# A change to a kernel

A Trainium2 kernel in raw Bass. Each change is traced through the code before it is run; then its result is given, and at the end why.

## The inputs

From the reference program:

~~~python
D_MODEL = 1024
BATCH = 1
SEQ = 256
DEPTH = 2
N_A = DEPTH // 2
N_B = DEPTH - N_A
M_HEADS = 4
M_DQK = 128
M_DV = D_MODEL // M_HEADS
M_CHUNK = 64
M_SPLITS = [M_HEADS * M_DQK, 2 * M_HEADS * M_DQK, 2 * M_HEADS * M_DQK + M_HEADS * M_DV,
            2 * M_HEADS * M_DQK + 2 * M_HEADS * M_DV, 2 * M_HEADS * M_DQK + 2 * M_HEADS * M_DV + M_HEADS]
M_IN = 2 * M_HEADS * M_DQK + 2 * M_HEADS * M_DV + 2 * M_HEADS
A_HEADS = 8
A_DH = D_MODEL // A_HEADS
ROT_DIM = A_DH // 4
ROPE_THETA = 500000.0
MOBA_BLOCK = 256
MOBA_TOPK = 3
Q_BLOCK = 128
D_FF = 2816
CONV_W = 3
EPS = 1e-6
D_CONV = 512
CONV_WIDTH = 31
N_HEADS = 8
D_HEAD_OUT = 64
D_ATTN = N_HEADS * D_HEAD_OUT
D_MIX = D_CONV + D_ATTN
Q_LORA = 256
KV_LORA = 128
N_IDX_HEADS = 8
D_IDX = 64
TOPK_MAX = 256
N_BUCKETS = 32
MAX_DISTANCE = 128
SPLIT_SIZES = (D_CONV, D_CONV, D_CONV, Q_LORA, KV_LORA, D_IDX, N_IDX_HEADS, D_ATTN)
D_IN_PROJ = sum(SPLIT_SIZES)
_drawn_inputs = setup_inputs
def setup_inputs(seed=0):
    out = dict(first_inputs(seed))
    for name, value in second_inputs(seed + 1).items():
        if name != "x":
            out[name + "_2"] = value
    return out
def setup_inputs(seed=0):
    import zlib
    import numpy as np
    out = dict(_drawn_inputs(seed))
    spreads = {}
    factors = {'kv_norm': 3.752,
     'k_norm': 4.663,
     'b_norm': 5.331,
     'b_q_norm': 4.8,
     'f_conv_b': 2.697,
     'conv_b_2': 3.037,
     'conv_ln_b_2': 4.277,
     'conv_ln_g_2': 2.87,
     'q_norm_g_2': 3.891,
     'kv_norm_g_2': 4.371,
     'g_post_2': 2.717}
    for name, (base, spread) in spreads.items():
        noise = np.random.default_rng([zlib.crc32(name.encode()), seed]).standard_normal(out[name].shape)
        drawn = base * np.exp(spread * noise) if base else spread * noise
        out[name] = __import__('jax').numpy.asarray(drawn.astype(out[name].dtype))
    for name, factor in factors.items():
        out[name] = (out[name] * factor).astype(out[name].dtype)
    return out
~~~

## The kernel

This version passes the check below. Parts that the changes do not touch are left out, as marked.

~~~python
from contextlib import ExitStack
import numpy as np
import concourse.bass as bass
from concourse import mybir
F32 = mybir.dt.float32
ALU = mybir.AluOpType
ACT = mybir.ActivationFunctionType
AX = mybir.AxisListType
P = 128
T = 256
TB = T // P
D = 1024
DC = D // P
EPS = 1e-6
# ... lines 15 to 20 left out
DEPTH = 2
# ... lines 22 to 42 left out
NCOL = -(-_n // P) * P
# ... lines 44 to 92 left out
def model(nc, I, out):
    with ExitStack() as ctx:
# ... lines 95 to 97 left out
        def S(name):
            if name not in sems:
                sems[name] = ctx.enter_context(nc.semaphore(name))
            return sems[name]
# ... lines 102 to 104 left out
        hT = sb("hT", [P, DC, T])
# ... lines 106 to 108 left out
        cols = sb("cols", [P, NCOL])
# ... lines 110 to 115 left out
        sml = sb("sml", [P, 192])
        mod = sb("mod", [P, DEPTH, 24])
        cact = sb("cact", [P, 8])
        pb = [ctx.enter_context(nc.psum_tensor(f"bank{i}", [P, 512], F32)) for i in range(8)]
        def W(a, b):
            return work[:, a:b]
        def pc(name, w, at=0):
# ... lines 123 to 128 left out
        ident = pc("ident", P)
# ... lines 130 to 132 left out
        m_v = three(W(2048, 4096), TB)
        m_o = three(W(4096, 6144), DC)
        m_num = three(W(6144, 8192), DC)
        m_gw = W(8192, 8704).rearrange("p (k n) -> p k n", k=DC)
        m_e = [W(8704 + 384 * i, 9088 + 384 * i) for i in range(2)]
        m_pt = [W(9472 + 384 * i, 9856 + 384 * i) for i in range(2)]
        m_y = xg
# ... lines 140 to 145 stand in the diff
        a_norm_cols = sml[:, 181:189]
        a_xq = three(W(0, 2048), DC)
        a_qT = three(W(0, 2048), 8)
        a_kt, a_qt = three(W(2048, 4096), TB), three(W(4096, 6144), TB)
        a_v = three(W(6144, 8192), TB)
# ... lines 151 to 153 left out
        a_rot = [W(10240 + 256 * i, 10496 + 256 * i).rearrange("p (b h d) -> p b h d", b=TB, h=8)
# ... lines 155 to 172 left out
        y_rows = x_rows
# ... lines 174 to 191 left out
        b_kvt = three(W(1792, 2048), TB)
# ... lines 193 to 198 left out
        b_sg = three(W(9348, 9860), 2)
        b_oT = three(W(10240, 12288), 8)
# ... lines 201 to 206 stand in the diff
        diag = three(ms[:, 0:T], TB)
        def cut(w, c, n=256):
# ... lines 209 to 219 left out
        def slot(n):
            return ring[:, place(n), :]
# ... lines 222 to 225 left out
        x_s = ring[:, 3, :].rearrange("p (k n) -> p k n", k=DC)
        t_x = [sq[:, 2 * i:2 * i + 2, :].rearrange("p a b -> p (a b)").rearrange("p (k n) -> p k n", k=4)
# ... lines 228 to 233 stand in the diff
        loads += [[(slot8(n), cut(I["b_w_q"][0], 256 * (n - 20)))] for n in range(20, 24)]
        loads += [[(slot8(n), cut(I["w_kv"], D + 256 * (n - 24)))] for n in range(24, 28)]
        loads += [[(slot8(n), cut(I["b_w_o"][0], 256 * (n - 28)))] for n in range(28, 32)]
        O_VAL, O_GATE, O_GC, O_CQ, O_KV, O_GA = 0, 512, 1024, 1536, 1792, 1992
        for l in range(DEPTH):
# ... lines 239 to 255 left out
        ring_count, before = [], []
# ... lines 257 to 263 left out
        def product(eng, n):
            eng.wait_ge(S("product"), n + 1)
        MIX_BANK = ((6, 7), (4, 5))
        X, CQ, KV, MEAN, VAR, OUT = range(6)
        def sums(l, i):
            return 4 + 4 * l + (0, 1, None, 2, 3)[i] + 1
        def sums_on_pe(l, i):
            return 4 + 5 * l + i + 1
# ... lines 272 to 278 stand in the diff
            def load(n):
                if before[n] is not None:
                    product(sp, before[n])
                for dst, src in loads[n]:
                    sp.dma_start(dst, src).then_inc(S(f"ring{place(n)}"), 16)
            def load_up(f, i, par, first=False):
                up = I["f_w_up"][f].rearrange("(k p) n -> p k n", p=P)
                if not first:
                    sp.wait_ge(S("up_done"), FF_STEPS * f + i - 1)
                for j, c in enumerate((i * 256, D_FF + i * 256)):
                    sp.dma_start(fring[:, par, j, :].rearrange("p (k n) -> p k n", k=8),
                                 up[:, :, bass.ds(c, 256)]).then_inc(S(f"f_up{par}"), 16)
            def load_down(f, i, par, first=False):
                down = I["f_w_down"][f].rearrange("(k p) n -> p k n", p=P)
                if not first:
                    sp.wait_ge(S("down_done"), FF_STEPS * f + i - 1)
                sp.dma_start(fring[:, par, 2, :].rearrange("p (k n) -> p k n", k=2),
                             down[:, bass.ds(2 * i, 2), :]).then_inc(S(f"f_down{par}"), 16)
            def load_ada(l, k):
                src = I["w_ada_2"][l].rearrange("(k p) n -> p k n", p=P)
                for half in range(2):
                    sp.wait_ge(S("ada_free"), 2 * (8 * l + k) + half + 1)
                    sp.dma_start(f_ada[:, half, :].unsqueeze(1),
                                 src[:, bass.ds(k, 1), 1536 * half:1536 * half + 1536])\
                        .then_inc(S(f"ada{half}"), 16)
            def ffn_loads(f):
                sp.wait_ge(S("up_done"), FF_STEPS * f + 1)
# ... lines 306 to 312 left out
            sp.wait_ge(S("x_in"), 32)
            for n in range(RING):
                if n == 2:
                    sp.wait_ge(S("param_in"), 16 * len(PIECES))
# ... lines 317 to 322 left out
            sp.wait_ge(S("rows_out"), 16)
            row = 3 * P + 1
            sp.dma_start(bass.AP(skewed, 0, [[row, P], [P * row, 8], [1, 3 * P]]),
                         bass.AP(scratch, 0, [[0, P], [3 * P, 8], [1, 3 * P]])).then_inc(S("bias_skewed"), 16)
            ffn_loads(0)
            sp.wait_ge(S("up_done"), FF_STEPS)
# ... lines 329 to 336 left out
            sp.wait_ge(S("up_done"), 2 * FF_STEPS)
            for n in range(36, 40):
                load(n)
            sp.wait_ge(S("bias_skewed"), 16)
            for dst, at, wide in ((biasT[:, :, 0:P], 2 * P - 1, P), (biasT[:, :, P:DIAG], P - 1, T)):
                sp.dma_start(dst, bass.AP(skewed, at, [[3 * P, P], [P * row, 8], [1, wide]])).then_inc(S("bias_in"), 16)
            sp.wait_ge(S("down_done"), 2 * FF_STEPS)
            for l in range(DEPTH):
                if l > 0:
                    sp.wait_ge(S("uv_done"), 3 * l)
                sp.dma_start(w_qidx, I["w_qidx_2"][l].rearrange("(k p) n -> p k n", p=P))\
                    .then_inc(S("small_in"), 16)
# ... lines 349 to 359 stand in the diff
            nc.gpsimd.memset(ones[:, :], 1.0).then_inc(S("ones_set"), 1)
            nc.gpsimd.memset(sml[:, 180:181], EPS).then_inc(S("ones_set"), 1)
# ... lines 362 to 364 left out
        def _(act):
            done = [0]
            def link(ins):
                done[0] = done[0] + 1
                ins.then_inc(S("act_step"), 1)
# ... lines 370 to 375 left out
            def guess(nn, tmp, dst):
                if nn >= 1:
                    act.wait_ge(S("rstd_done"), nn)
                nc.scalar.activation(dst, tmp, ACT.Exp, scale=-0.5).then_inc(S("guess_done"), 1)
            roots_of_ms = [0]
            def root_of_ms(nn, src, tmp, dst):
                roots_of_ms[0] += 1
                act.wait_ge(S("ms_done"), roots_of_ms[0])
                if nn >= 1:
                    act.wait_ge(S("rstd_done"), nn)
                after(link(nc.scalar.activation(tmp, src, ACT.Ln)))
                guess(nn, tmp, dst)
            def root(nn, sums_done, logs_done, bank, size, at=0):
                act.wait_ge(S("ss_done"), sums_done)
                if nn >= 1:
                    act.wait_ge(S("rstd_done"), nn)
# ... lines 392 to 395 left out
            def squares(k):
                tables(LN_EXP)
                for m in range(4):
                    act.wait_ge(S("h_ready"), 4 * k + m + 1)
                    nc.scalar.activation(sq[:, 2 * m:2 * m + 2, :], hT[:, 2 * m:2 * m + 2, :],
                                         ACT.Square).then_inc(S("sq_done"), 1)
            act.dma_start(ident, I["consts"][:, 0:P]).then_inc(S("ident_in"), 16)
# ... lines 403 to 434 left out
            nc.scalar.activation(cols[:, 0:512], pb[4][:, :], ACT.Copy).then_inc(S("cols_done"), 1)
# ... lines 436 to 448 left out
            for s in range(4):
# ... lines 450 to 452 left out
                for b in range(TB):
                    nc.scalar.activation(m_v[:, b, 256 * s:256 * s + 256], pb[(6 + s) % 8][:, 256 * b:256 * b + 256],
                                         ACT.Copy, scale=rcol[:, b:b + 1]).then_inc(S("m_v_out"), 1)
# ... lines 456 to 467 left out
            def numer(h):
                act.wait_ge(S("m_num_done"), h + 1)
                bank = pb[h % 2][:, :].rearrange("p (a b) -> p a b", a=2)
                nc.scalar.activation(m_num[:, 2 * h:2 * h + 2, :], bank, ACT.Copy).then_inc(S("m_num_out"), 1)
# ... lines 472 to 486 left out
            def ffn(f):
                def step(g, i, par, plain=False):
                    if not plain:
                        for c in range(2):
                            act.wait_ge(S("up_three"), 2 * (g - 1 - f) + c + 1)
                            nc.scalar.activation(f_p1[c], pb[4 + 2 * c][:, 0:P], ACT.Copy).then_inc(S("p1_out"), 1)
# ... lines 493 to 520 left out
            def rows_out(s):
                product(act, 16 + s)
                dst = (a_kt, a_qt, a_v)[s // 4]
                for b in range(TB):
                    c = 256 * (s % 4)
                    nc.scalar.activation(dst[:, b, c:c + 256], pb[banks[s]][:, 256 * b:256 * b + 256],
                                         ACT.Copy, scale=rcol[:, b:b + 1]).then_inc(S("tok_out"), 1)
# ... lines 528 to 546 left out
            for i, dst in ((0, a_kT), (1, a_qT)):
                for m in range(4):
                    act.wait_ge(S("a_turned"), 4 * i + m + 1)
                    nc.scalar.activation(dst[:, 2 * m:2 * m + 2, :],
                                         three(pb[(5, 6, 7, 0, 1, 2, 3, 4)[4 * i + m]][:, :], 2),
                                         ACT.Copy, scale=sml[:, 128 + i:129 + i]).then_inc(S("turn_out"), 1)
# ... lines 553 to 583 left out
            def attend(l):
                tables(LN_EXP)
                for n in range(10):
                    if 1 <= n < 9:
                        h = 8 * (1 + l) + n - 1
                        act.wait_ge(S("recip_done"), 8 * l + n)
                        for b, (x, y) in enumerate(((0, P), (P, DIAG))):
                            at = 144 + 2 * ((n - 1) % 2) + b
                            ins = nc.scalar.activation(p_sb[(n - 1) % 2][:, x:y], p_sb[(n - 1) % 2][:, x:y], ACT.Copy,
                                                       scale=sml[:, at:at + 1])
                        ins.then_inc(S("p_ready"), 1)
# ... lines 595 to 618 left out
            def layer(l):
                tables(LN_EXP)
                for m in range(4):
                    act.wait_ge(S("h_ready"), 4 * (4 + l) + m + 1)
                    nc.scalar.activation(xr[:, 2 * m + 1, 0:T], hT[:, 2 * m + 1, :], ACT.Copy,
                                         scale=gains[l][0][:, 2 * m + 1:2 * m + 2]).then_inc(S("xr_odd"), 1)
                    nc.scalar.activation(sq[:, 2 * m:2 * m + 2, :], hT[:, 2 * m:2 * m + 2, :],
                                         ACT.Square).then_inc(S("sq_done"), 1)
                root(root_no(l, X), sums_on_pe(l, X), logs(l, X), pb[7][:, 0:T], D)
                def shift(k):
                    act.wait_ge(S("xn_done"), 8 * l + k + 1)
                    nc.scalar.activation(xg[:, k, :], xg[:, k, :], ACT.Identity, bias=mod[:, l, k:k + 1])\
                        .then_inc(S("xs_done"), 1)
                def tap0(c):
                    act.wait_ge(S("glu_done"), 4 * l + c + 1)
                    if l > 0:
                        act.wait_ge(S("yn_done"), l)
# ... lines 636 to 641 stand in the diff
                    nc.scalar.activation(b_sg[:, c, :], b_gv[:, 2 * c, 0:T], ACT.Sigmoid,
                                         bias=b_gv[:, 2 * c, T:T + 1]).then_inc(S("glu_gate"), 1)
                    if c == 0:
                        shift(0)
                        shift(1)
                    tap0(c)
# ... lines 648 to 653 stand in the diff
                nc.scalar.activation(sq[:, 0:2, :], bank, ACT.Square).then_inc(S("cq_out"), 1)
                nc.scalar.activation(b_cq, bank, ACT.Copy).then_inc(S("cq_out"), 1)
                root(root_no(l, CQ), sums_on_pe(l, CQ), logs(l, CQ), pb[6][:, 0:T], 256)
                product(act, 35 + 16 * l)
                nc.scalar.activation(sq[:, 2, :], pb[5][:, 0:T], ACT.Square).then_inc(S("cq_out"), 1)
                nc.scalar.activation(b_kv, pb[5][:, 0:T], ACT.Copy).then_inc(S("cq_out"), 1)
                nc.scalar.activation(b_kidx[0:64, :], pb[5][0:64, T:2 * T], ACT.Copy).then_inc(S("cq_out"), 1)
                nc.scalar.activation(widx_row[64:72, :], pb[5][64:72, T:2 * T], ACT.Copy)\
# ... lines 662 to 664 left out
                root(root_no(l, KV), sums_on_pe(l, KV), logs(l, KV), pb[6][:, 0:T], 128, at=T)
# ... lines 666 to 679 left out
                nc.scalar.activation(b_kvt, three(pb[5][:, 0:T], 2), ACT.Copy).then_inc(S("kvt_out"), 1)
# ... lines 681 to 691 left out
                for m in range(2):
                    product(act, 39 + 16 * l + m)
# ... lines 694 to 698 left out
                root(root_no(l, VAR), sums_on_pe(l, VAR), logs(l, VAR), pb[3][:, 0:T], D_CONV)
# ... lines 700 to 702 left out
                    nc.scalar.activation(b_z[:, c, :], b_z[:, c, :], ACT.Silu,
                                         bias=col("conv_ln_b_2", 4 * l + c)).then_inc(S("zs_done"), 1)
# ... lines 705 to 712 stand in the diff
                            product(act, 45 + 16 * l + 2 * j)
                        bank = pb[MIX_BANK[j][b]][:, :]
# ... lines 715 to 730 stand in the diff
            def feat(n, bank, x, w=None, nk=DC, chunks=2, at=0, x_ready=None, last_of_slot=True):
                w = slot8(n) if w is None else w
                arrived(pe, n)
                for c in range(chunks):
                    for k in range(nk):
                        if c == 0 and x_ready is not None:
                            x_ready(k)
                        last = mm(bank[:, T * c:T * (c + 1)], w[:, k, at + P * c:at + P * (c + 1)], x[:, k, :],
                                  start=(k == 0), stop=(k == nk - 1))
                return last.then_inc(S("product"), 1) if last_of_slot else last
            def token(n, bank, x, x_ready=None):
# ... lines 742 to 748 left out
                last.then_inc(S("product"), 1)
            def ss(n, bank, src=None):
                pe.wait_ge(S("sum_done"), n)
                mm(bank, ones[:, 0:P], sq[:, 0, :] if src is None else src, start=True, stop=True).then_inc(S("ss_done"), 1)
# ... lines 753 to 767 left out
            nc.tensor.transpose(pb[7][:, 0:8], a_norm_rows, ident[0:8, 0:8]).then_inc(S("a_norm_turned"), 1)
# ... lines 769 to 788 left out
            pe.wait_ge(S("rstd_done"), 1)
# ... lines 790 to 856 left out
            pe.wait_ge(S("rstd_done"), 2)
# ... lines 858 to 980 left out
            pe.wait_ge(S("rstd_done"), 4)
# ... lines 982 to 1005 left out
            def values(n):
                if n < 8:
                    i, b, half = n // 4, n // 2 % 2, n % 2
# ... lines 1009 to 1017 left out
                    if n % 4 == 3:
                        last.then_inc(S("product"), 1)
# ... lines 1020 to 1026 left out
                    pe.wait_ge(S("o_out"), 8)
                feat(28 + m, pb[m], a_oT)
            ffn(1, 3)
# ... lines 1030 to 1035 stand in the diff
                    for c in range(2):
                        if i == 1:
                            pe.wait_ge(S("glu_done"), 4 * l + c + 1)
                        for k in range(DC):
                            if i == 0 and c == 0:
# ... lines 1041 to 1052 stand in the diff
                            last = mm(pb[1 + 2 * c][:, 0:wide], slot8(load + 1)[:, k, P * c:P * (c + 1)], x[:, k, :],
                                      start=(k == 0), stop=(k == DC - 1))
                        last.then_inc(S("gate_half" if c == 0 else "product"), 1)
                def kv_sum():
                    pe.wait_ge(S("cq_out"), 6 * l + 6)
                    pe.wait_ge(S("cqn_done"), l + 1)
                    mm(pb[6][:, 0:T], ones[:, 0:P], sq[:, 2, :], start=True, stop=True).then_inc(S("ss_done"), 1)
                    for b in range(TB):
                        last = nc.tensor.transpose(pb[4][:, 8 * b:8 * b + 8], widx_row[64:72, P * b:P * (b + 1)],
                                                   ident[64:72, 64:72])
                    last.then_inc(S("wcol_turned"), 1)
# ... lines 1064 to 1069 stand in the diff
                    for k in range(DC):
# ... lines 1071 to 1076 stand in the diff
                arrived(pe, n + 6)
                pe.wait_ge(S("small_in"), 32 * (l + 1))
                w_uq = slot(n + 6).rearrange("p (k n) -> p k n", k=2)
# ... lines 1080 to 1086 left out
                for b in range(TB):
                    last = nc.tensor.transpose(pb[5][:, P * b:P * (b + 1)], b_kvn[:, P * b:P * (b + 1)], ident)
# ... lines 1089 to 1115 left out
                def conv_gates(i):
                    m, c, half = i // 4, i // 2 % 2, i % 2
# ... lines 1118 to 1126 left out
                    if i % 4 == 3:
                        last.then_inc(S("product"), 1)
                def mix(j, b, k0, k1):
                    bank = pb[MIX_BANK[j][b]]
                    for m in range(2):
                        load = n + 12 + 2 * j + m
                        if k0 == 4 and b == 0:
                            arrived(pe, load)
                        for k in range(k0, k1):
                            last = mm(bank[:, T * m:T * (m + 1)], y2[:, k, P * b:P * (b + 1)],
                                      slot8(load)[:, k, :], start=(m == 0 and k == 4),
                                      stop=(k == 3), skip_group_check=True)
                        if k0 <= 2 and k1 == 4 and b == 1:
                            last.then_inc(S("product"), 1)
                    if k1 == 4 and b == 0:
                        last.then_inc(S("mix_done"), 1)
# ... lines 1143 to 1195 left out
                mix(1, 1, 4, 7)
                pe.wait_ge(S("y2_attn"), 3 * l + 3)
                mix(0, 0, 7, 8)
                mix(0, 1, 7, 8)
                mix(1, 0, 7, 8)
                mix(1, 1, 7, 8)
                w_pw2 = slot(n + 11).rearrange("p (k n) -> p k n", k=CC)
                feat(n + 11, pb[0], b_z, w=w_pw2, nk=CC, at=0, last_of_slot=False,
                     x_ready=lambda k: pe.wait_ge(S("zs_done"), CC * l + k + 1)).then_inc(S("pw2_first"), 1)
                feat(n + 11, pb[1], b_z, w=w_pw2, nk=CC, at=256)
                pe.wait_ge(S("y2_conv"), 2 * l + 1)
# ... lines 1207 to 1236 stand in the diff
            done = [0, 0]
            def link(ins):
                ins.then_inc(S("dve_step"), 1)
# ... lines 1240 to 1243 left out
            def then(ins):
                after(link(ins))
            def mean_square(logs_done, bank, dst, size):
                dve.wait_ge(S("ln_done"), logs_done)
                then(v.tensor_scalar(dst, bank, -0.5 / size, -0.5 * EPS, ALU.mult, ALU.add))
            def newton(nn, a, y, t, by=None):
                dve.wait_ge(S("guess_done"), nn + 1)
                then(v.tensor_tensor(t, y, a, ALU.mult))
                then(v.tensor_tensor(t, t, y, ALU.mult))
                if by is not None:
                    then(v.tensor_tensor(y, y, by, ALU.mult))
                v.scalar_tensor_tensor(y, t, 1.5, y, ALU.add, ALU.mult).then_inc(S("rstd_done"), 1)
                dve.wait_ge(S("rstd_done"), nn + 1)
            def fold(x, n, last):
# ... lines 1258 to 1260 left out
                v.tensor_tensor(x[:, 0, :], x[:, 0, :], x[:, 1, :], ALU.add).then_inc(S(last), 1)
            def gained(k, dst, name, sem, at=0, pairs=range(4)):
                for c in range(2 * pairs[0], 2 * pairs[-1] + 2):
                    if c % 2 == 0:
                        dve.wait_ge(S("h_ready"), 4 * k + c // 2 + 1)
                    v.tensor_scalar(dst[:, c, :], hT[:, c, :], col(name, at + c), None, ALU.mult)\
                        .then_inc(S(sem), 1)
            def fold_pairs(sem, base):
# ... lines 1269 to 1271 left out
                v.tensor_tensor(sq[:, 0, :], sq[:, 0, :], sq[:, 1, :], ALU.add).then_inc(S("sum_done"), 1)
# ... lines 1273 to 1283 left out
            def add_pair(m, bank):
                x = hT[:, 2 * m:2 * m + 2, :]
                v.tensor_tensor(x, x, three(bank[:, :], 2), ALU.add).then_inc(S("h_ready"), 1)
            for m in range(4):
                dve.wait_ge(S("x_turned"), m + 1)
                v.tensor_copy(hT[:, 2 * m:2 * m + 2, :], three(pb[m][:, :], 2)).then_inc(S("h_ready"), 1)
# ... lines 1290 to 1327 left out
            def m_decay(h):
# ... lines 1329 to 1334 left out
                v.tensor_tensor(e[:, T:DIAG], src[:, P:T], pc("mask_st", P), ALU.add).then_inc(S("m_tmp"), 1)
# ... lines 1336 to 1341 left out
            for h in range(M_HEADS):
# ... lines 1343 to 1354 left out
                v.tensor_tensor(x[:, 0, :], x[:, 0, :], x[:, 1, :], ALU.add).then_inc(S("m_sqs"), 1)
# ... lines 1356 to 1364 left out
            v.tensor_scalar(rows[0:4, 5, :], r0, 1.0 / M_DV, EPS, ALU.mult, ALU.add).then_inc(S("ms_done"), 1)
            a, y, t = rows[0:4, 5, :], rows[0:4, 7, :], rows[0:4, 2, :]
            dve.wait_ge(S("ms_done"), 1)
            dve.wait_ge(S("guess_done"), 2)
# ... lines 1369 to 1371 left out
            for h in range(M_HEADS):
# ... lines 1373 to 1379 left out
                for i in range(2):
                    c = 2 * h + i
                    ins = v.scalar_tensor_tensor(m_y[:, c, :], m_num[:, c, :], col("a_h_norm", c), m_o[:, c, :],
                                                 ALU.mult, ALU.mult)
                ins.then_inc(S("m_y_done"), 1)
# ... lines 1385 to 1390 left out
            def modulation(l, m0, m1):
# ... lines 1392 to 1400 left out
                then(v.tensor_tensor(mod[:, l, :], mod[:, l, :], cols[:, a:a + 24], ALU.add))
            def raw(l, m):
                dve.wait_ge(S("h_ready"), 4 * (4 + l) + m + 1)
                v.tensor_scalar(xr[:, 2 * m, 0:T], hT[:, 2 * m, :], gains[l][0][:, 2 * m:2 * m + 1], None, ALU.mult)\
                    .then_inc(S("xr_even"), 1)
            def layer_gains(l):
                gp, gq = gains[l]
# ... lines 1408 to 1414 stand in the diff
                mean_square(nth + 1, pb[0][:, 0:T], ms[:, 0:T], D)
                newton(nn, ms[:, 0:T], rbc, nwt[:, 0:T])
                for c in range(DC):
                    ins = v.scalar_tensor_tensor(x_s[:, c, :], hT[:, c, :], col("f_norm", DC * f + c), rbc,
                                                 ALU.mult, ALU.mult)
                ins.then_inc(S("x_s_ready"), 1)
# ... lines 1421 to 1427 left out
                def plain_out(g):
                    dve.wait_ge(S("up_done"), g + 1)
                    for q in range(2):
                        ins = v.tensor_tensor(f_u[:, q, :, 2:2 + T], three(pb[6 + q][:, :], 2), rbc2, ALU.mult)
                    ins.then_inc(S("u_ready"), 1)
                def products_out(g):
                    for c in range(2):
# ... lines 1435 to 1448 left out
                        ins = v.tensor_tensor(f_u[:, 1, c, 2 + P:2 + T], f_u43[c][:, 1, :], two[:, 0:P], ALU.add)
                    ins.then_inc(S("u_ready"), 1)
                def step(g, i, par, ada=None, plain=False, turn=None):
# ... lines 1452 to 1458 left out
                    for tap in (1, 2):
                        marks = [] if tap == 1 else marks
                        new = []
                        for q in (1, 0):
                            for c in range(2):
# ... lines 1464 to 1468 left out
                                ins = v.scalar_tensor_tensor(f_t[q][:, c, :], f_u[:, q, c, tap:tap + T],
                                                             col(f"f_conv_w{f}", 44 * tap + n), f_t[q][:, c, :],
                                                             ALU.mult, ALU.add)
                                if tap == 2 and q == 1 and c == 1:
                                    ins.then_inc(S("gate_conv"), 1)
# ... lines 1474 to 1477 left out
                    if ada is not None:
                        for half in range(2):
                            dve.wait_ge(S(f"ada{half}"), ada + 16 * 8 * f)
                            acc = f_acc[:, 1536 * half:1536 * half + 1536]
                            k = cact[:, bass.ds(i - 2, 1)]
                            ins = v.scalar_tensor_tensor(acc, f_ada[:, half, :], k, acc, ALU.mult, ALU.add)
                            ins.then_inc(S("ada_free"), 1)
                            dve.wait_ge(S("ada_free"), ada_turn(g, half))
# ... lines 1486 to 1535 left out
            for i, x in ((0, a_kt), (1, a_qt)):
# ... lines 1537 to 1540 left out
                v.tensor_scalar(sml[:, 0:16], sml[:, 0:16], 1.0 / A_DH, EPS, ALU.mult, ALU.add)\
                    .then_inc(S("ms_done"), 1)
                dve.wait_ge(S("ms_done"), 2 + i)
                dve.wait_ge(S("guess_done"), nn + 1)
# ... lines 1545 to 1563 left out
            def attention(a, scale, added, between=None):
                for n in range(9):
                    if n < 8:
# ... lines 1567 to 1571 left out
                        for b, (lo, hi) in enumerate(((0, P), (P, DIAG))):
                            ins = v.tensor_tensor_reduce(x[:, lo:hi], pb[n % 2][:, lo:hi], extra[:, lo:hi],
# ... lines 1574 to 1595 left out
            def layer(l):
                n = 32 + 16 * l
                gp, gq = gains[l]
# ... lines 1599 to 1601 left out
                def normed(k0, k1):
                    for k in range(k0, k1):
                        v.scalar_tensor_tensor(xg[:, k, :], hT[:, k, :], gp[:, k:k + 1], rbc, ALU.mult, ALU.mult)\
                            .then_inc(S("xn_done"), 1)
# ... lines 1606 to 1645 left out
                v.tensor_tensor(sq[:, 1, :], sq[:, 1, :], sq[:, 0, :], ALU.add).then_inc(S("sum_done"), 1)
# ... lines 1647 to 1650 left out
                for c in range(2):
                    ins = v.scalar_tensor_tensor(b_cqn[:, c, :], b_cq[:, c, :], col("q_norm_g_2", 2 * l + c), rbc,
                                                 ALU.mult, ALU.mult)
                ins.then_inc(S("cqn_done"), 1)
# ... lines 1655 to 1670 left out
                for r, heads in enumerate(IDX_ORDER):
# ... lines 1672 to 1675 left out
                    for i, h in enumerate(heads):
# ... lines 1677 to 1683 left out
                        ins = v.scalar_tensor_tensor(acc, relu[r % 2][:, wide * i:wide * (i + 1)],
# ... lines 1685 to 1687 left out
                        else:
                            ins.then_inc(S("relu_read"), 1)
# ... lines 1690 to 1698 left out
                def masked_bias(m):
                    if l == 0 and m == 0:
                        dve.wait_ge(S("bias_in"), 32)
                    v.tensor_tensor(am[:, 2 * m:2 * m + 2, :], biasT[:, 2 * m:2 * m + 2, :],
                                    kmask.unsqueeze(1).broadcast_to([P, 2, DIAG]), ALU.add).then_inc(S("am_done"), 1)
# ... lines 1704 to 1710 left out
                for n_head in range(9):
# ... lines 1712 to 1715 left out
                    if n_head < 8:
# ... lines 1717 to 1722 left out
                        for b, (lo, hi) in enumerate(((0, P), (P, DIAG))):
                            ins = v.tensor_tensor_reduce(x[:, lo:hi], pb[n_head % 2][:, lo:hi], am[:, n_head, lo:hi],
                                                         -KV_LORA ** -0.5, 3.4e38, ALU.add, ALU.min,
                                                         sml[:, at + b:at + b + 1])
                        ins.then_inc(S("max_done"), 1)
# ... lines 1728 to 1751 left out
                newton(root_no(l, VAR), ms[:, 0:T], rbc, nwt[:, 0:T])
# ... lines 1753 to 1756 left out
                for m in range(2):
                    if m == 0:
                        dve.wait_ge(S("pw2_first"), l + 1)
                    else:
# ... lines 1761 to 1788 stand in the diff
INPUTS = ["x", "a_norm", "a_w_in", "a_b_gates", "a_h_norm", "a_w_out", "kv_norm", "w_kv", "k_norm", "b_norm",
          "b_w_q", "b_q_norm", "b_w_o", "f_norm", "f_w_up", "f_conv_w", "f_conv_b", "f_w_down", "c_2",
# ... lines 1791 to 1808 left out
~~~

## The check

Each version is built for the chip and then run in the instruction-level simulator with its race detector on. The run must end, and the outputs must be finite and agree with the reference within bounds. A version can fail by a data race, a semaphore race, a deadlock, NaN or inf, wrong values, a read of memory that it has not written, or a refusal by the build. The simulator fills memory that was never written with NaN and refuses most reads of bytes that still belong to an earlier tile.

## Change 1, to the kernel above

~~~diff
--- before.py
+++ after.py
@@ -140,6 +140,7 @@
         m_sqn = sq[:, 0:4, :]
         rows = W(9856, 11904)[0:36, :].rearrange("p (a t) -> p a t", a=8)
         scratch = nc.dram_tensor("bias_rows", (8, 3 * P), F32)
+        gain_row = nc.dram_tensor("gain_row", (1, D), F32)
         skewed = nc.dram_tensor("bias_skewed", (8, P * (3 * P + 1)), F32)
         pstage = three(W(0, NCOL), NTURN)
         a_norm_rows = W(11776, 11904)[0:8, :]
@@ -201,6 +202,7 @@
         b_ysq = three(W(0, 1024), CC)
         xr = W(9864, 9864 + DC * (T + 1)).rearrange("p (k t) -> p k t", k=DC)
         b_gv = W(4096, 4096 + 4 * (T + 1)).rearrange("p (a t) -> p a t", a=4)
+        h_tok = hT[:, :, :].rearrange("p a b -> p (a b)").rearrange("p (b n) -> p b n", b=TB)
         rstd_one = rstd[:, 0:T + 1]
         gains = [(sml[:, 148:156], sml[:, 172:180]), (sml[:, 156:164], sml[:, 164:172])]
         b_ytok = W(2048, 4096).rearrange("p (b n) -> p b n", b=TB)
@@ -228,6 +230,7 @@
                for i in range(4)]
         def slot8(n):
             return slot(n).rearrange("p (k n) -> p k n", k=8)
+        gain_all = slot(56)[:, 0:D]
         loads = [[(slot8(n), cut(I["a_w_in"][0], 256 * n))] for n in range(12)]
         loads += [[(slot8(n), cut(I["a_w_out"][0], 256 * (n - 12)))] for n in range(12, 16)]
         loads += [[(slot8(n), cut(I["w_kv"], 256 * (n - 16)))] for n in range(16, 20)]
@@ -272,7 +275,7 @@
         def logs(l, i):
             return 4 + 4 * l + (0, 1, 2, None, 3)[i] + 1
         def root_no(l, i):
-            return 7 + 5 * l + (0, 1, 2, None, 3, 4)[i]
+            return 7 + 6 * l + (0, 1, 2, None, 3, 4)[i]
         block = ctx.enter_context(nc.Block())
         @block.sync
         def _(sp):
@@ -349,11 +352,17 @@
                 sp.dma_start(w_uv, I["w_uv_2"][l].rearrange("h p n -> p h n")).then_inc(S("small_in"), 16)
                 for n in (range(40, 48) if l == 0 else range(48, 64)):
                     load(n)
-            for half in range(2):
-                for b in range(TB):
-                    sp.wait_ge(S("y_cp"), 2 * half + b + 1)
-                    sp.dma_start(out[0, P * b:P * (b + 1), 512 * half:512 * half + 512],
-                                 y_rows[:, b, 512 * half:512 * half + 512]).then_inc(S("stored"), 16)
+            sp.wait_ge(S("gains_set"), 2)
+            sp.dma_start(bass.AP(gain_row, 0, [[1, P], [P, DC]]), gains[1][1],
+                         allow_slow_non_contiguous=True).then_inc(S("gain_row_out"), 16)
+            product(sp, 56)
+            sp.wait_ge(S("gain_row_out"), 16)
+            sp.dma_start(gain_all, bass.AP(gain_row, 0, [[0, P], [1, D]])).then_inc(S("gain_in"), 16)
+            for b in range(TB):
+                for j in range(2):
+                    sp.wait_ge(S("out_ready"), 2 * b + j + 1)
+                    sp.dma_start(out[0, P * b:P * (b + 1), 512 * j:512 * j + 512],
+                                 h_tok[:, b, 512 * j:512 * j + 512]).then_inc(S("stored"), 16)
             sp.wait_ge(S("stored"), 64)
         @block.gpsimd
         def _(pool):
@@ -636,6 +645,12 @@
                     nc.scalar.activation(b_y[:, c, :], b_a[:, c, 0:T], ACT.Identity,
                                          bias=col("conv_b_2", 4 * l + c),
                                          scale=col("conv_w_2", 124 * l + c)).then_inc(S("conv0_done"), 1)
+                def tokens_out(b):
+                    act.wait_ge(S("xn_done"), 8 * DEPTH)
+                    for half in range(2):
+                        act.wait_ge(S("h_turned"), 4)
+                        nc.scalar.activation(h_tok[:, b, 512 * half:512 * half + 512], pb[4 + 2 * b + half][:, :], ACT.Copy)\
+                            .then_inc(S("tokens_cp"), 1)
                 tables(SIGMOID)
                 for c in range(2):
                     act.wait_ge(S("gate_scaled"), 2 * l + c + 1)
@@ -648,6 +663,8 @@
                     if c == 0:
                         for k in range(2, DC):
                             shift(k)
+                    if l == 1:
+                        tokens_out(c)
                 tables(LN_EXP)
                 product(act, 34 + 16 * l)
                 bank = three(pb[4][:, :], 2)
@@ -705,8 +722,8 @@
                 act.wait_ge(S("gates_cp"), 2 * l + 2)
                 nc.scalar.activation(y2[:, 0:4, :], y2[:, 0:4, :], ACT.Silu).then_inc(S("conv_gate"), 1)
                 tables(LN_EXP)
-                for j in range(2):
-                    for b in range(TB):
+                for b in range(TB):
+                    for j in range(2):
                         if b == 0:
                             act.wait_ge(S("mix_done"), 2 * l + j + 1)
                         else:
@@ -715,16 +732,12 @@
                         nc.scalar.activation(sq[:, 4 * j + 2 * b:4 * j + 2 * b + 2, :].rearrange("p a b -> p (a b)"), bank,
                                              ACT.Square, accum_out=sml[:, 2 * j + b:2 * j + b + 1])\
                             .then_inc(S("out_sq"), 1)
-                        nc.scalar.activation(b_ytok[:, b, 512 * j:512 * j + 512], bank, ACT.Copy)\
-                            .then_inc(S("out_cp"), 1)
-                root_of_ms(root_no(l, OUT), sml[:, 4:6], sml[:, 6:8], sml[:, 8:10])
+                        if l == 0:
+                            nc.scalar.activation(b_ytok[:, b, 512 * j:512 * j + 512], bank, ACT.Copy)\
+                                .then_inc(S("out_cp"), 1)
+                    root_of_ms(root_no(l, OUT) + b, sml[:, 4 + b:5 + b], sml[:, 6 + b:7 + b], sml[:, 8 + b:9 + b])
             for l in range(DEPTH):
                 layer(l)
-            for half in range(2):
-                for b in range(TB):
-                    act.wait_ge(S("h_turned"), 2 * half + b + 1)
-                    nc.scalar.activation(y_rows[:, b, 512 * half:512 * half + 512], pb[4 + 2 * b + half][:, :],
-                                         ACT.Copy).then_inc(S("y_cp"), 1)
         @block.tensor
         def _(pe):
             mm = nc.tensor.matmul
@@ -1030,6 +1043,11 @@
             pe.wait_ge(S("mod_red"), 10)
             def layer(l):
                 n = 32 + 16 * l
+                def turn_tokens(b, half, chunks):
+                    for c in chunks:
+                        last = nc.tensor.transpose(pb[4 + 2 * b + half][:, P * (c % 4):P * (c % 4) + P],
+                                                   hT[:, c, P * b:P * (b + 1)], ident)
+                    return last
                 def glu(load, i, between):
                     x, wide = (xr, T + 1) if i == 0 else (xg, T)
                     arrived(pe, load)
@@ -1041,12 +1059,20 @@
                                 pe.wait_ge(S("xr_odd" if k % 2 else "xr_even"), 4 * l + k // 2 + 1)
                             last = mm(pb[2 * c][:, 0:wide], slot8(load)[:, k, P * c:P * (c + 1)], x[:, k, :],
                                       start=(k == 0), stop=(k == DC - 1))
+                            if l == 1 and i == 0 and c == 0 and k % 2 == 1:
+                                turned = turn_tokens(0, k // 4, (k - 1, k))
+                                if k in (3, 7):
+                                    turned.then_inc(S("h_turned"), 1)
                         if c == 0:
                             arrived(pe, load + 1)
                             if i == 1:
                                 between()
                         else:
                             last.then_inc(S("product"), 1)
+                            if l == 1 and i == 0:
+                                turn_tokens(1, 0, range(4)).then_inc(S("h_turned"), 1)
+                                pe.wait_ge(S("rstd_done"), root_no(l, X) + 1)
+                                turn_tokens(1, 1, range(4, 8)).then_inc(S("h_turned"), 1)
                         for k in range(DC):
                             if i == 0 and c == 0 and k == 4:
                                 between()
@@ -1064,6 +1090,8 @@
                 glu(n, 0, lambda: ss(sums(l, X), pb[7][:, 0:T]))
                 if l == 0:
                     pe.wait_ge(S("mod_red"), 12)
+                if l == 1:
+                    pe.wait_ge(S("tokens_cp"), 2)
                 feat(n + 2, pb[4], xg, x_ready=lambda k: pe.wait_ge(S("xs_done"), 8 * l + k + 1))
                 arrived(pe, n + 3)
                 for at, wide in ((0, P), (P, 72)):
@@ -1071,6 +1099,8 @@
                         last = mm(pb[5][0:wide, 2 * at:2 * at + T], slot8(n + 3)[:, k, at:at + wide], xg[:, k, :],
                                   start=(k == 0), stop=(k == DC - 1))
                     if at == 0:
+                        if l == 1:
+                            pe.wait_ge(S("tokens_cp"), 4)
                         ss(sums(l, CQ), pb[6][:, 0:T], sq[:, 1, :])
                 last.then_inc(S("product"), 1)
                 glu(n + 4, 1, kv_sum)
@@ -1207,30 +1237,26 @@
                 mix(0, 0, 0, 2)
                 pe.wait_ge(S("y2_conv"), 2 * l + 2)
                 mix(0, 0, 2, 4)
+                mix(1, 0, 0, 4)
                 mix(0, 1, 0, 4)
-                for b in range(TB):
-                    mix(1, b, 0, 4)
-                for m in range(4):
-                    for c in range(2):
-                        for b in range(TB):
-                            if m == 0 and c == 0:
-                                pe.wait_ge(S("diag_done"), 2 * l + b + 1)
-                            if m == 2 and c == 0 and b == 0:
-                                pe.wait_ge(S("out_cp"), 4 * l + 4)
+                mix(1, 1, 0, 2)
+                def turn_back(b):
+                    pe.wait_ge(S("out_cp"), 2 * b + 2)
+                    pe.wait_ge(S("diag_done"), b + 1)
+                    for m in range(4):
+                        for c in range(2):
                             at = 256 * m + P * c
-                            last = mm(pb[m][:, T * c + P * b:T * c + P * (b + 1)], b_ytok[:, b, at:at + P],
+                            last = mm(pb[m][:, T * c + P * b:T * c + P * b + P], b_ytok[:, b, at:at + P],
                                       diag[:, b, :], start=True, stop=True)
-                    last.then_inc(S("y_turned"), 1)
+                        if b == 1:
+                            last.then_inc(S("y_turned"), 1)
+                if l == 0:
+                    turn_back(0)
+                mix(1, 1, 2, 4)
+                if l == 0:
+                    turn_back(1)
             for l in range(DEPTH):
                 layer(l)
-            for half in range(2):
-                for b in range(TB):
-                    for c in range(4):
-                        if b == 0 and c % 2 == 0:
-                            pe.wait_ge(S("h_ready"), 24 + 2 * half + c // 2 + 1)
-                        last = nc.tensor.transpose(pb[4 + 2 * b + half][:, P * c:P * (c + 1)],
-                                                   hT[:, 4 * half + c, P * b:P * (b + 1)], ident)
-                    last.then_inc(S("h_turned"), 1)
         @block.vector
         def _(dve):
             v = nc.vector
@@ -1408,7 +1434,8 @@
                 a = COLS["g_pre_2"][0] + 8 * l
                 then(v.scalar_tensor_tensor(gp, mod[:, l, 8:16], 1.0, cols[:, a:a + 8], ALU.add, ALU.mult))
                 a = COLS["g_post_2"][0] + 8 * l
-                then(v.tensor_tensor(gq, mod[:, l, 16:24], cols[:, a:a + 8], ALU.mult))
+                v.tensor_tensor(gq, mod[:, l, 16:24], cols[:, a:a + 8], ALU.mult).then_inc(S("gains_set"), 1)
+                dve.wait_ge(S("gains_set"), l + 1)
             def ffn(f, nth, nn):
                 residual_norm(nth)
                 g0 = FF_STEPS * f
@@ -1761,28 +1788,44 @@
                         product(dve, n + 11)
                     x = y2[:, 2 * m:2 * m + 2, :]
                     v.tensor_tensor(x, x, three(pb[m][:, :], 2), ALU.mult).then_inc(S("y2_conv"), 1)
-                dve.wait_ge(S("out_sq"), 4 * l + 4)
-                a, y = sml[:, 4:6], sml[:, 8:10]
-                then(v.tensor_tensor(a, sml[:, 0:2], sml[:, 2:4], ALU.add))
-                v.tensor_scalar(a, a, 1.0 / D, EPS, ALU.mult, ALU.add).then_inc(S("ms_done"), 1)
-                dve.wait_ge(S("ms_done"), 4 + l)
-                dve.wait_ge(S("guess_done"), root_no(l, OUT) + 1)
-                then(v.tensor_scalar(a, a, -0.5, None, ALU.mult))
-                newton(root_no(l, OUT), a, y, sml[:, 10:12])
                 if l + 1 < DEPTH:
                     v.memset(rstd[:, T:T + 1], 1.0)
                     v.tensor_copy(xr[:, :, T:T + 1], mod[:, l + 1, 0:DC].unsqueeze(2))
                 for b in range(TB):
-                    v.tensor_scalar(diag[:, b, :], ident, y[:, b:b + 1], None, ALU.mult)\
-                        .then_inc(S("diag_done"), 1)
-                for m in range(4):
-                    dve.wait_ge(S("y_turned"), 4 * l + m + 1)
-                    for c in range(2):
-                        x = hT[:, 2 * m + c, :]
-                        ins = v.scalar_tensor_tensor(x, pb[m][:, T * c:T * (c + 1)],
-                                                     gq[:, 2 * m + c:2 * m + c + 1], x, ALU.mult, ALU.add)
-                    ins.then_inc(S("h_ready"), 1)
-                    if l + 1 < DEPTH:
+                    if l == 1:
+                        dve.wait_ge(S("gain_in"), 16)
+                        for j in range(2):
+                            if b == 0:
+                                dve.wait_ge(S("mix_done"), 2 * l + j + 1)
+                            else:
+                                product(dve, n + 13 + 2 * j)
+                            v.tensor_tensor(b_ytok[:, b, 512 * j:512 * j + 512], pb[MIX_BANK[j][b]][:, :],
+                                            gain_all[:, 512 * j:512 * j + 512], ALU.mult).then_inc(S("gained_out"), 1)
+                    dve.wait_ge(S("out_sq"), 4 * l + 2 * b + 2)
+                    a, y = sml[:, 4 + b:5 + b], sml[:, 8 + b:9 + b]
+                    then(v.tensor_tensor(a, sml[:, b:b + 1], sml[:, 2 + b:3 + b], ALU.add))
+                    v.tensor_scalar(a, a, 1.0 / D, EPS, ALU.mult, ALU.add).then_inc(S("ms_done"), 1)
+                    dve.wait_ge(S("ms_done"), 4 + 2 * l + b)
+                    dve.wait_ge(S("guess_done"), root_no(l, OUT) + b + 1)
+                    then(v.tensor_scalar(a, a, -0.5, None, ALU.mult))
+                    newton(root_no(l, OUT) + b, a, y, sml[:, 10 + b:11 + b])
+                    if l == 0:
+                        v.tensor_scalar(diag[:, b, :], ident, y, None, ALU.mult).then_inc(S("diag_done"), 1)
+                    else:
+                        dve.wait_ge(S("gained_out"), 2 * b + 2)
+                        dve.wait_ge(S("tokens_cp"), 4)
+                        for j in range(2):
+                            x = h_tok[:, b, 512 * j:512 * j + 512]
+                            v.scalar_tensor_tensor(x, b_ytok[:, b, 512 * j:512 * j + 512], y, x, ALU.mult, ALU.add)\
+                                .then_inc(S("out_ready"), 1)
+                if l == 0:
+                    for m in range(4):
+                        dve.wait_ge(S("y_turned"), m + 1)
+                        for c in range(2):
+                            x = hT[:, 2 * m + c, :]
+                            ins = v.scalar_tensor_tensor(x, pb[m][:, T * c:T * (c + 1)],
+                                                         gq[:, 2 * m + c:2 * m + c + 1], x, ALU.mult, ALU.add)
+                        ins.then_inc(S("h_ready"), 1)
                         raw(l + 1, m)
             for l in range(DEPTH):
                 layer(l)
~~~

### Trace

1. Hunks in order.
- DRAM `gain_row` (1, 1024) is added.
- `h_tok` is a token-major view of `hT`.
- `gain_all` is columns 0:1024 of `slot(56)`.
- `root_no` stride goes from 5 to 6.
- SP: the gain row goes out and is broadcast back. The output is stored from `h_tok` under `out_ready`.
- ACT: `tokens_out(b)` copies banks 4..7 into `h_tok`, with `tokens_cp`. The out loop becomes b-major, `out_cp` is for l=0 only, and there is one root per b. The final copies are removed.
- PE: layer 1 transposes `hT` into banks 4..7 inside `glu`. New waits go before banks 4 and 6 are reused. The mixes are reordered and `turn_back` split. The final transposes are removed.
- DVE: `gains_set` is added. Layer 1 multiplies the mix banks by `gain_all` into `b_ytok`. Norms run per b, and the final add goes into `h_tok`.

2. Root numbers. Layer 0 gives X 7, CQ 8, KV 9, VAR 10, OUT 11 and 12, and layer 1 begins at 13 and ends at 18. Each `newton` adds one to `rstd_done` and each `guess` one to `guess_done`, so the stride of 6 is dense. `ms_done` was 3 before the layers (old wait `4 + l`). The new waits `4 + 2 * l + b` give 4, 5, 6, 7, and `roots_of_ms` gives the same four. Hidden lines with literal root numbers in the layers cannot be judged.

3. Mix order. `product` is incremented inside the m loop for b=1 when `k0 <= 2 and k1 == 4`. `mix(0, 1, 0, 4)` gives two and `mix(1, 1, 2, 4)` gives two, while `mix(1, 1, 0, 2)` gives none. The total of four holds, and `product(45 + 16l + 2j)` matches. `mix_done` comes from `mix(0,0,2,4)` and `mix(1,0,0,4)`, in that order.

4. Does `turn_back(0)` deadlock in layer 0? It waits for `out_cp` 2 and `diag_done` 1. ACT reaches `out_cp` 2 with b=0, j=0,1, needing only `mix_done` 1 and 2, both issued. DVE needs `out_sq` 2, then the guess of root 11. ACT issues that before asking for b=1's `product`. No cycle exists. The interleaved accumulation is in bank 5 and `turn_back` writes banks 0..3, so no `start=True` clears its bits. In banks 0..3, b=1's `start=True` clears bits only; b=0's finished columns keep their data, as the Trainium skill's PSUM page states. `y_turned` reaches 4 after b=1.

5. Layer 1 transposes. At k=1,3,5,7 of c=0, chunks (0,1)..(6,7) go to banks 4 and 5. The `xr_odd`/`xr_even` waits stand behind `h_ready` of each pair, so `hT` is final. ACT's last reads of banks 4..7 in layer 0 were covered by `out_cp` 4 in `turn_back(1)`. Bank 6 gets b=1, half 0. Bank 7 holds the X sum, read by ACT and DVE; PE waits for `rstd_done` 14, which is `newton` 13. That closes it. `h_turned` totals 4.

6. `tokens_out` overwrites `hT`. Its readers are PE (`h_turned` 4), DVE's `raw` and `normed` (`xn_done` 16), and ACT's own earlier `xr_odd` copies and squares. ACT has already needed `xn_done` 16 in `shift(7)` at c=0, so that wait adds no cycle. `h_turned` 4 needs only X's root and the c=1 products, none of which depend on `tokens_out`. PE reuses bank 4 after `tokens_cp` 2 and bank 6 after 4. ACT reaches 4 before `product(act, 34 + 16 * l)`, and needs only gate values PE has made. This closes.

7. Gain row. The DRAM offset is p + 128k, so column index equals feature index, matching the channel order of `hT`. `gains_set` 2 orders the read of `gains[1][1]`, `gain_row_out` 16 orders the reload, and `product(sp, 56)` means slot 56 has been read. No load beyond 63 is printed; `place` is left out. `gain_in` is waited on by DVE. The removed `link` leaves the `act_step`-style counter consistent, and `gains_set` is waited on at once.

8. The moved `memset` and `tensor_copy` write column T of `xr`, which overlaps `b_oT` (10240..12288). PE's waits show that `y2_attn` is due before the pointwise product `pw2`, and DVE is past `pw2_first` and `product(dve, n + 11)`. The attention products reading `b_oT` precede those on PE, so the overlap appears closed.

9. Layer 1 out stage, b=0, j=0. ACT: `act.wait_ge(S("mix_done"), 2 * l + j + 1)`, threshold 3, then `ACT.Square` on `pb[MIX_BANK[0][0]]`, bank 6, all 128 partitions and 512 columns. DVE: `dve.wait_ge(S("mix_done"), 2 * l + j + 1)`, also 3, then `tensor_tensor` reading `pb[6]`. Does anything order those two reads?
- `gain_in` comes from SP after `product` 57, which is earlier than the mixes and unrelated to `Square`.
- DVE's wait on `out_sq`, `4 * l + 2 * b + 2`, stands after both multiplies.
- Before `Square`, ACT waits for neither `gained_out` nor anything else that DVE issues at or after the multiply.
So neither read is ordered before the other. The next trips repeat it: bank 4 at `mix_done` 4, then bank 7 and bank 5 at the same `product` counts.

10. Can timing keep them apart? Both engines wake on the same increment. DVE has finished `y2_conv`, which PE needed before that mix. ACT has finished its `conv_gate` SiLU, needed for the same product, apart from a possible table switch. Each then streams 512 columns. Even if a table load delayed the first, bank 4 and the b=1 banks remain unordered. The Trainium skill's PSUM page states that two different engines on one bank and quadrant collide, ScalarE read with VectorE read included, raising `PSUM_COLLISION`, with wrong data for colliding readers.

11. Is that pair kept apart elsewhere? `mean_square` has `dve.wait_ge(S("ln_done"), logs_done)` before DVE reads the bank ACT's `Ln` has read. The multiply there uses nothing that `Ln` produced, so the wait serves to separate two reads of one bank. The old output stage had ACT alone read the mix banks. The new multiply has no such wait.

12. Remaining: `b_ytok` is written by DVE in layer 1 and read only by DVE, under `gained_out`. `h_tok` is added to after `tokens_cp` 4 and stored after `out_ready`; 2b+j+1 matches the order and `stored` reaches 64. `sml` columns 4+b, 8+b, 10+b are disjoint per b. All closed.

13. Counts, values and deadlock tests close. The one opening is on every layer-1 mix bank: ACT's `Square` and DVE's `gained_out` multiply read the same PSUM bank with no order between them. The forecast is a bank conflict. The remaining doubt is whether the detector flags two reads.

Verdict before the run: it fails with a data race (chance of passing: 27 in 100).

### Result

The version failed with a data race.

~~~text
PsumBankConflict: PSUM bank conflict (core 0): Activation READ(bank6) and the earlier DVE READ(bank6) both use PSUM bank 6, partitions 0-31, and nothing orders them: the earlier instruction is DVE instruction #1349 and engine Activation is only synchronized with DVE instructions through #1348.
Prior Instruction I-6707 : DVE TensorTensor wait:S[mix_done]>=3 out=[dt.float32@work_set+2048:[[12288, 128], [1, 512]]] in=[dt.float32@bank6_set:[[512, 128], [1, 512]], dt.float32@ring_set+8192:[[16384, 128], [1, 512]]] op=AluOpType.mult  update:S[gained_out]++1
Current Instruction I-1576 : ACT Activation wait:S[mix_done]>=3 out=[dt.float32@sq_set:[[2048, 128], [1, 512]], dt.float32@sml_set:[[192, 128], [1, 1]]] in=[dt.float32@bank6_set:[[512, 128], [1, 512]], 0, 1, 0] func=ActivationFunctionType.Square  update:S[out_sq]++1
~~~

## Trying a fix

Step 9 found it: in the message, DVE I-6707 (#1349) is the `gained_out` multiply, and Activation I-1576 is the `Square`; both read bank6 at `mix_done` 3. A repair must make each multiply follow its own bank's `out_sq`, since every trip repeats the slip.

~~~diff
--- before.py
+++ after.py
@@ -1800,4 +1800,5 @@
                             else:
                                 product(dve, n + 13 + 2 * j)
+                            dve.wait_ge(S("out_sq"), 4 * l + 2 * b + j + 1)
                             v.tensor_tensor(b_ytok[:, b, 512 * j:512 * j + 512], pb[MIX_BANK[j][b]][:, :],
                                             gain_all[:, 512 * j:512 * j + 512], ALU.mult).then_inc(S("gained_out"), 1)
~~~

ACT raises `out_sq` in the order b, then j, so the layer-1 thresholds 5, 6, 7 and 8 name the banks 6, 4, 7 and 5. ACT issues both squares of one b before it waits for that b's `ms_done`, so no cycle arises. Both engines reached layer 1's last stage, so a hidden fault would likely sit in the tail, for example in the `gain_all` reload, the sums into `h_tok`, the stores or the values. Those counts closed in the trace. Chance of passing: 88 in 100.

The patched version passed the check.

The run confirms that the detector accepts the ordered reads, and the printed layer-1 stage passes; the patched version was not run on a chip. The patch cures the fault, giving up the overlap of `Square` and multiply within a bank. A `gained_out` wait in ACT before layer 1's `Square` would also order them, so a repair need not put the multiply second. The forecast puts "the `gain_all` reload" in the tail, but `gain_in` 16 stood before the failing multiply.

## Why change 1 failed

Two engines on one PSUM bank and quadrant must be ordered, reads included. The rule comes from the message and from the Trainium skill's PSUM page, which measured ScalarE read against VectorE read raising a collision error, mostly with wrong data. Before the change ACT alone read the mix banks, with Square and then Copy on one queue. A chip would be harmed whenever the reads overlap; this kernel was not run on one.

The trace in hindsight. The trace's forecast was right. Step 9 decided it, setting the two equal waits beside the late `out_sq` wait; step 11's contrast with `ln_done` supports it.

There is a slip. Step 8 says that the moved `memset` and `tensor_copy` both write column T of `xr`; the `tensor_copy` does, while the `memset` writes `rstd[:, T:T + 1]`.

Recounted and holding: roots 7 to 18, `ms_done` 4 to 7, `h_turned` 4, `stored` 64.

Step 10's remark on the SiLU and table switch, and step 8's "appears closed", lean on left-out lines. Step 13's doubt whether two reads are flagged is settled by the message. The patched version keeps the closed parts and passes, so the simulator objects to none of them.

To carry over. When a change gives a second engine a read of a PSUM bank that another engine already reads after the same producer, look for a wait, or a chain of waits, that puts one read after the other wherever they share a quadrant of the bank; sharing the producer's wait does not order them.
